# A change to a kernel

A Trainium2 kernel in raw Bass. Each change is traced through the code before it is run; then its result is given, and at the end why.

## The inputs

From the reference program:

~~~python
D_MODEL = 2048
BATCH = 1
SEQ = 256
DEPTH = 1
CHUNK = 64
Q_BLOCK = 128
ROPE_THETA = 500000.0
ROPE_FRACTION = 4
NORM_EPS = 1e-6
ATTN_HEAD_DIM = 128
ATTN_WIDTH = D_MODEL // 2
ATTN_HEADS = ATTN_WIDTH // ATTN_HEAD_DIM
ATTN_KV_HEADS = max(1, ATTN_HEADS // 4)
KV_WIDTH = ATTN_KV_HEADS * ATTN_HEAD_DIM
IDX_HEADS = 8
IDX_HEAD_DIM = 64
TOPK_MAX = 256
RWKV_HEAD_DIM = 64
RWKV_WIDTH = D_MODEL - ATTN_WIDTH
RWKV_HEADS = RWKV_WIDTH // RWKV_HEAD_DIM
DECAY_LORA = 64
ICLR_LORA = 64
GATE_LORA = 64
GN_EPS = 64e-5
MIX_WIDTH = ATTN_WIDTH + RWKV_WIDTH
D_FF = 5632
PROJ_SPLITS = (ATTN_WIDTH, KV_WIDTH, KV_WIDTH,
               IDX_HEADS * IDX_HEAD_DIM, IDX_HEAD_DIM, IDX_HEADS,
               RWKV_WIDTH, RWKV_WIDTH, RWKV_WIDTH,
               DECAY_LORA, ICLR_LORA, GATE_LORA)
PROJ_WIDTH = sum(PROJ_SPLITS)
kernel_name = 'hymba_dsa_rwkv7_macaron_block'
~~~

The reference program's inputs, by name, type and shape:

~~~text
x: float32 [1, 256, 2048]
ffn1_norm: float32 [1, 2048]
ffn1_w_gate: float32 [1, 2048, 5632]
ffn1_w_up: float32 [1, 2048, 5632]
ffn1_w_down: float32 [1, 5632, 2048]
mix_norm: float32 [1, 2048]
w_in: float32 [1, 2048, 5384]
w_out: float32 [1, 2048, 2048]
rwkv_mu_r: float32 [1, 1024]
rwkv_mu_k: float32 [1, 1024]
rwkv_mu_v: float32 [1, 1024]
rwkv_mu_w: float32 [1, 64]
rwkv_mu_a: float32 [1, 64]
rwkv_mu_g: float32 [1, 64]
rwkv_w0: float32 [1, 1024]
rwkv_w2: float32 [1, 64, 1024]
rwkv_a0: float32 [1, 1024]
rwkv_a2: float32 [1, 64, 1024]
rwkv_g2: float32 [1, 64, 1024]
rwkv_k_k: float32 [1, 1024]
rwkv_k_a: float32 [1, 1024]
rwkv_r_k: float32 [1, 16, 64]
rwkv_gn_gain: float32 [1, 1024]
rwkv_gn_bias: float32 [1, 1024]
ffn2_norm: float32 [1, 2048]
ffn2_w_gate: float32 [1, 2048, 5632]
ffn2_w_up: float32 [1, 2048, 5632]
ffn2_w_down: float32 [1, 5632, 2048]
final_norm: float32 [2048]
~~~

## The kernel

This version passes the check below. Parts that the changes do not touch are left out, as marked.

~~~python
from contextlib import ExitStack
import numpy as np
import concourse.bass as bass
from concourse import mybir
F32 = mybir.dt.float32
F32R = mybir.dt.float32r
ALU = mybir.AluOpType
ACT = mybir.ActivationFunctionType
AX = mybir.AxisListType
P = 128
D = 2048
S = 256
TB = S // P
F = 5632
COLS = 512
KD = D // P
KF = F // P
# ... lines 18 to 21 left out
SLOTS = 4
KT = 2
GD = KD // KT
GF = KF // KT
FC = F // COLS
DC = D // COLS
MIX_GROUPS = 11 * GD + DC * GD
# ... lines 29 to 72 left out
def build(nc, a, out):
    with ExitStack() as ctx:
# ... lines 75 to 81 left out
        def sem(name):
            return ctx.enter_context(nc.semaphore(name))
        UNIT = NT * S * 4
        arena = sb("arena", [P, 11 * UNIT // 4])
        xh = sb("xh", [P, KD, S], F32R)
        xl = sb("xl", [P, KD, S], F32R)
# ... lines 88 to 101 left out
        pcol = sb("pcol", [P, P])
        prow2 = sb("prow2", [2, P])
        pcol2 = sb("pcol2", [P, 2])
        squares = sb("squares", [P, TB, DC])
# ... lines 106 to 108 left out
        silu, act = stage[:, 0], stage[:, 1]
        quads = silu.rearrange("p b c -> p (b c)").rearrange("p (q m h j) -> p h m q j", q=4, m=4, h=TB)
        quads_out = silu.rearrange("p b c -> p (b c)").rearrange("p (q r) -> p q r", q=4)
        quads_in = act.rearrange("p b c -> p (b c)").rearrange("p (a r) -> p a r", a=4)
        landed = act.rearrange("p b c -> p (b c)").rearrange("p (a m h j) -> p h m a j", a=4, m=4, h=TB)
        def at(name, shape, where, unit=0, plus=0, dt=F32):
            return nc.alloc_sbuf_tensor_at(name, shape, dt, offset=address[where.name] + unit * UNIT + plus)
        KB = 1024
# ... lines 117 to 136 left out
        rows_of = at("rows_of", [P, TB, P], arena, 5, 4 * KB)
# ... lines 138 to 147 left out
        states = (at("state0", [P, NT, C], arena, 7), at("state1", [P, NT, C], arena, 7, 2 * KB))
        sa = at("sa", [P, RW], arena, 7, 4 * KB)
        hstat = at("hstat", [P, 3, S], arena, 8)
        b_tok = at("b_tok", [P, TB, RW], arena, 8)
        lora_g = at("lora_g", [P, RW], arena, 8, 4 * KB)
        nsys = at("nsys", [P, 1024], arena, 9)
        tinv = at("tinv", [P, 1024], arena, 9, 4 * KB)
        t_plain = at("t_plain", [P, 2 * RH, 32], arena, 9)
        xm = at("xm", [P, 2 * RH, 32], arena, 9, 4 * KB)
# ... lines 157 to 159 left out
        top8 = at("top8", [P, 8], arena, 10, 2 * KB)
        top = [at(f"top{i}", [P, 3 * AH], arena, 10, 2 * KB + 64 + 96 * i) for i in range(TB)]
        packed = at("packed", [P, 2, S], arena, 10, 3 * KB)
        rk = (at("rk0", [P, 4, S], arena, 10), at("rk1", [P, 4, S], stage))
        lora_gs = at("lora_gs", [P, 1, S], arena, 10, 5 * KB)
        lora_wa = at("lora_wa", [P, 1, S], arena, 10, 6 * KB)
        kr = at("kr", [P, 2, S], arena, 10, 6 * KB)
        subst = at("subst", [P, 1024], stage)
        vals = at("vals", [P, TB, S], stage)
        qi = at("qi", [P, 5, S], stage, plus=2 * KB)
        center = at("center", [P, P], stage, plus=7 * KB)
        bx0 = at("bx0", [P, 2 * RH, C], x)
        relu = at("relu", [P, 2, 4, S], arena, 2)
        att = ((at("att00", [P, 4, P], arena, 0), at("att01", [P, 4, S], arena, 0, 2 * KB)),
               (at("att10", [P, 4, P], xh), at("att11", [P, 4, S], xh, plus=2 * KB)))
        diag = ((at("diag00", [P, 4, P], arena, 0, 6 * KB), at("diag01", [P, 4, P], arena, 2, 6 * KB)),
                (at("diag10", [P, 4, P], xh, plus=6 * KB), at("diag11", [P, 4, P], xl, plus=6 * KB)))
        prob_t = ((at("prob_t00", [P, 1, 4, P], arena, 2), at("prob_t01", [P, 2, 4, P], arena, 2, 2 * KB)),
# ... lines 178 to 183 stand in the diff
        widx = sb("widx", [P, TB, IDX_HEADS])
        ka1 = sb("ka1", [P, NT])
        mu1 = sb("mu1", [P, 3 * NT])
# ... lines 187 to 192 stand in the diff
        psB = pb("psB", [P, TB, COLS])
        psT = pb("psT", [P, 2 * COLS])
        psM = pb("psM", [P, 2 * COLS])
        pA, pB = (ps[:, :, :].rearrange("p b c -> p (b c)") for ps in (psA, psB))
        pT, pM = psT[:, :], psM[:, :]
        PER = 2 * GD
        m0 = FC * PER + DC * GF
# ... lines 200 to 207 left out
        x_landed = [sem(f"x_landed{c}") for c in range(DC)]
# ... lines 209 to 214 left out
        xs_turned = sem("xs_turned")
        xh_ready = sem("xh_ready")
        xl_ready = sem("xl_ready")
        silu_ready = sem("silu_ready")
        act_ready = sem("act_ready")
# ... lines 220 to 225 stand in the diff
        gain_landed = sem("gain_landed")
        scaled_act = sem("scaled_act")
        scaled_dve = sem("scaled_dve")
        out_stored = sem("out_stored")
# ... lines 230 to 244 left out
        def load_group(sp, src, base, n, per, j, ncol=COLS):
            g = base + j
            slot = g % SLOTS
            if not (isinstance(n, int) and g + n * per < SLOTS):
# ... lines 249 to 251 left out
        def split_hi(base, n, per, j, ncol=COLS):
# ... lines 253 to 256 left out
            if not (isinstance(n, int) and g + n * per < SLOTS):
                nc.scalar.wait_ge(group_used, n * per + g - SLOTS + 1)
            nc.scalar.copy(whi[:, slot, :, 0:ncol], raw[:, slot, :, 0:ncol]).then_inc(hi_ready, 1)
        def split_lo(base, n, per, j, ncol=COLS):
# ... lines 261 to 263 left out
            if not (isinstance(n, int) and g + n * per < SLOTS):
                nc.vector.wait_ge(group_used, n * per + g - SLOTS + 1)
            nc.vector.tensor_tensor(wlo[:, slot, :, 0:ncol], raw[:, slot, :, 0:ncol],
                                    whi[:, slot, :, 0:ncol].bitcast(F32), ALU.subtract).then_inc(lo_ready, 1)
        def wait_group(base, n, per, j):
            nc.tensor.wait_ge(lo_ready, n * per + base + j + 1)
        def project_tokens(ps, h, l, base, n, per, j, k0, first, last, ncol=COLS):
            wait_group(base, n, per, j)
            slot = (base + j) % SLOTS
            for t in range(KT):
                for tb in range(TB):
                    tok = slice(tb * P, tb * P + P)
                    for p, (lhs, rhs) in enumerate(((h, whi), (h, wlo), (l, whi))):
                        mm = nc.tensor.matmul(ps[:, tb, 0:ncol], lhs[:, k0 + t, tok], rhs[:, slot, t, 0:ncol],
                                              start=(first and t == 0 and p == 0),
                                              stop=(last and t == KT - 1 and p == 2))
            mm.then_inc(group_used, 1)
        def rows(w, k0):
            return w[k0 * P:(k0 + KT) * P, :].rearrange("(t p) n -> p t n", p=P)
        def squares_act(f, c):
            if f == 0:
# ... lines 285 to 292 stand in the diff
        def root_act(f):
            nc.scalar.wait_ge(norm_step, 3 * f + 2)
            nc.scalar.activation(ss[:, f, 0:2], ss[:, f, 0:2], ACT.Sqrt).then_inc(root_ready, 1)
        def mean_dve(f):
            nc.vector.wait_ge(square_ready, TB * DC * (f + 1))
            nc.vector.tensor_reduce(ss[:, f, 0:2], squares[:, :, :], AX.X, ALU.add).then_inc(norm_step, 1)
            nc.vector.wait_ge(norm_step, 3 * f + 1)
            nc.vector.tensor_scalar(ss[:, f, 0:2], ss[:, f, 0:2], 1.0 / D, NORM_EPS, ALU.mult, ALU.add)\
                .then_inc(norm_step, 1)
        def inverse_dve(f):
            nc.vector.wait_ge(root_ready, f + 1)
            nc.vector.reciprocal(rstd[:, f, :], ss[:, f, 0:2]).then_inc(norm_step, 1)
# ... lines 305 to 310 stand in the diff
            return (psT, psM)[c % 2]
        def turn_x(f, c):
            if f == 0:
# ... lines 314 to 322 stand in the diff
            ps = turned_in(f, c)
            for t in range(QK):
                for tb in range(TB):
                    k = c * QK + t
# ... lines 327 to 335 stand in the diff
                g = f * KD + k
                mm = nc.scalar.activation(xh[:, k, :], ps[:, t * S:t * S + S], ACT.Copy, scale=pcol[:, g:g + 1])
# ... lines 338 to 343 stand in the diff
                g = f * KD + k
                mm = nc.vector.scalar_tensor_tensor(xl[:, k, :], ps[:, t * S:t * S + S], pcol[:, g:g + 1],
                                                    xh[:, k, :].bitcast(F32), ALU.mult, ALU.subtract)
            mm.then_inc(xl_ready, 1)
        def quads_store(sp, f, n):
# ... lines 349 to 354 left out
            sp.dma_start(quads_in, quads_dram.rearrange("q i a r -> (q i) a r")).then_inc(quads_landed, 16)
        def turned_tokens(arr, n, tb):
            return arr[:, bass.ds(n * 4, 4), tb * P:tb * P + P].rearrange("p m (a j) -> p m a j", a=4)
        def ffn_load(sp, f, base, w_gate, w_up, w_down):
            def chunk(n):
# ... lines 360 to 365 stand in the diff
                    if j == 2 and not (isinstance(n, int) and n == 0):
                        quads_load(sp, f, n - 1)
                    load_group(sp, rows(w_up, j * KT)[:, :, bass.ds(col, COLS)], base, n, PER, GD + j)
            chunk(0)
            if f == 1:
                sp.dma_start(fgain, a["final_norm"].rearrange("(o d) -> o d", o=1).to_broadcast([P, D]))\
                    .then_inc(gain_landed, 16)
            with sp.Fori(1, FC) as n:
                chunk(n)
            down = base + FC * PER
            def down_half(m, first):
                for j in range(2 * GF):
                    if first and j == 6:
# ... lines 379 to 389 stand in the diff
                if not (isinstance(n, int) and n == 0 and f == 0):
                    nc.scalar.wait_ge(act_ready, n + f * FC)
                if isinstance(n, int) and n == 0:
                    rstd_ready(nc.scalar, 2 * f)
                for tb in range(TB):
                    last = nc.scalar.activation(silu[:, tb, :], psA[:, tb, :], ACT.Silu, scale=rstd[:, 2 * f, tb:tb + 1])
# ... lines 396 to 401 left out
            def chunk(n, first):
                for j in range(PER):
                    if not (first and j < SLOTS):
                        split_hi(base, n, PER, j)
                    if first:
                        first_act(j)
                    if j == GD + SLOTS - 1:
                        if not first:
                            nc.scalar.wait_ge(quads_stored, n * 64 + 64 * f * FC)
                        silu_gate(n)
                    if j == GD + SLOTS and not first:
# ... lines 413 to 415 left out
            with nc.scalar.Fori(2, FC) as n:
                chunk(n, False)
            down = base + FC * PER
            for j in range(SLOTS):
                split_hi(down, 0, 2 * GF, j)
            for j in range(SLOTS, DC * GF):
                split_hi(down, 0, 0, j)
                if j == GD + SLOTS:
# ... lines 424 to 430 stand in the diff
                nc.vector.wait_ge(silu_ready, n + (f * FC + 1))
                nc.vector.wait_ge(group_used, n * PER + (base + PER))
                if not (isinstance(n, int) and n == 0 and f == 0):
                    nc.vector.wait_ge(hl_ready, n + f * FC)
                for tb in range(TB):
                    last = nc.vector.scalar_tensor_tensor(act[:, tb, :], psB[:, tb, :], rstd[:, 2 * f, tb:tb + 1],
                                                          silu[:, tb, :], ALU.mult, ALU.mult)
# ... lines 438 to 443 left out
            def turned_lo(n):
                nc.vector.wait_ge(hh_ready, n + (f * FC + 1))
                for tb in range(TB):
                    last = nc.vector.tensor_tensor(turned_tokens(hl, n, tb), landed[:, tb],
                                                   turned_tokens(hh, n, tb).bitcast(F32), ALU.subtract)
                last.then_inc(hl_ready, 1)
            def chunk(n, first):
                for j in range(PER):
                    if not (first and j < SLOTS):
                        split_lo(base, n, PER, j)
                    if j == SLOTS - 1 and not first:
                        gate_up(n - 1)
                        turn_quads(n - 1)
                    if first:
                        first_dve(j)
                    elif j == GD + SLOTS + 1:
# ... lines 460 to 462 left out
            with nc.vector.Fori(2, FC) as n:
                chunk(n, False)
            down = base + FC * PER
            for j in range(SLOTS):
                split_lo(down, 0, 2 * GF, j)
            gate_up(FC - 1)
            turn_quads(FC - 1)
            for c in range(DC):
                for j in range(GF):
                    if c or j >= SLOTS:
                        split_lo(down, 0, 0, c * GF + j)
                    if not c and j == GD + SLOTS + 1:
# ... lines 475 to 481 stand in the diff
        def add_down(f, down, c):
            nc.vector.wait_ge(group_used, down + (c + 1) * GF)
            ps = (psA, psB)[c % 2]
            nc.vector.scalar_tensor_tensor(x[:, :, c * COLS:(c + 1) * COLS], ps[:, :, :], 0.5,
                                           x[:, :, c * COLS:(c + 1) * COLS], ALU.mult, ALU.add)\
                .then_inc(x_added, 1)
        def gain_dve(c):
            if c == 0:
                nc.vector.wait_ge(gain_landed, 16)
            nc.vector.wait_ge(square_ready, TB * (3 * DC + c + 1))
            cols_ = slice(c * COLS, (c + 1) * COLS)
            tt(x[:, :, cols_], x[:, :, cols_], fgain[:, cols_].unsqueeze(1).to_broadcast([P, TB, COLS]), ALU.mult)\
# ... lines 494 to 498 left out
        def params_dve():
            nc.vector.wait_ge(params_turned, 2)
            nc.vector.tensor_copy(pcol2[:, :], psM[:, P:P + 2])
            nc.vector.tensor_copy(pcol[:, KD:P], psM[:, KD:P]).then_inc(params_ready, 1)
        def ffn_pe(f, base):
            def chunk(n, first):
                if not first:
                    nc.tensor.wait_ge(silu_ready, n + f * FC)
                for j in range(GD):
                    if first and j % 2 == 0:
                        if f == 0:
                            if j == 0:
                                turn_x(0, 0)
                                turn_x(0, 1)
                                turn_x(0, 2)
                        elif j == 2:
                            turn_x(2, 3)
                        nc.tensor.wait_ge(xl_ready, 4 * (2 * f) + j // 2 + 1)
                    project_tokens(psA, xh, xl, base, n, PER, j, j * KT, j == 0, j == GD - 1)
                    if first and f == 0 and j == 1:
                        turn_x(0, 3)
                if not first:
                    nc.tensor.wait_ge(act_ready, n + f * FC)
                elif f == 0:
                    turn_params()
                for j in range(GD):
                    project_tokens(psB, xh, xl, base, n, PER, GD + j, j * KT, j == 0, j == GD - 1)
            chunk(0, True)
            chunk(1, False)
            with nc.tensor.Fori(2, FC) as n:
                chunk(n, False)
            down = base + FC * PER
            nc.tensor.wait_ge(silu_ready, (f + 1) * FC)
            nc.tensor.wait_ge(hl_ready, (f + 1) * FC - 1)
            for c in range(DC):
                if c == 1:
                    nc.tensor.wait_ge(act_ready, (f + 1) * FC)
# ... lines 536 to 543 stand in the diff
                                   j == 0, j == GF - 1)
        FFN_GROUPS = FC * PER + DC * GF
        ki_col, wi_col, rkv_col = 2048, 2112, 2120
        lora_col = rkv_col + 3 * RW
        KI, WI, LORA = 0, 64, 72
# ... lines 549 to 559 left out
        def load_small(sp):
# ... lines 561 to 569 left out
            sp.wait_ge(x_added, DC)
            sp.dma_start(lora_w[0:64, :], a["rwkv_w2"]).then_inc(lora_landed, 16)
            sp.dma_start(lora_w[64:P, :], a["rwkv_a2"]).then_inc(lora_landed, 16)
        def load_in(sp, g0, g1):
            for g in range(g0, g1):
                c, j = g // GD, g % GD
# ... lines 576 to 581 stand in the diff
            for c in range(DC):
                sp.dma_start(x_dram[c], x[:, :, c * COLS:(c + 1) * COLS]).then_inc(x_stored, 16)
        def reload_x(sp):
            sp.wait_ge(x_stored, 16 * DC)
            full(sp, "ys", NCHUNK - 1)
            for c in range(DC):
# ... lines 588 to 591 left out
        def mix_load(sp):
# ... lines 593 to 598 left out
            load_out(sp, 2, DC * GD)
        def mix_pool(pool):
            full(pool, "kn", 0)
            stored(pool, "kn", 0)
# ... lines 603 to 606 left out
        def project_channels(ps, cts, base, n, per, j, k0, first, last):
            slot = (base + j) % SLOTS
            for i, ct in enumerate(cts):
                for t in range(KT):
                    for p, (w, h) in enumerate(((whi, xh), (wlo, xh), (whi, xl))):
                        mm = nc.tensor.matmul(ps[:, i * S:(i + 1) * S], w[:, slot, t, ct * P:(ct + 1) * P],
                                              h[:, k0 + t, :], start=(first and t == 0 and p == 0 and i % 2 == 0),
                                              stop=(last and t == KT - 1 and p == 2), skip_group_check=True)
            return mm
        def project_small_tokens(ps, at, step, col, width, base, j, k0, first, last):
            slot = (base + j) % SLOTS
            for t in range(KT):
                for tb in range(TB):
                    tok = slice(tb * P, tb * P + P)
                    for p, (h, w) in enumerate(((xh, whi), (xh, wlo), (xl, whi))):
                        mm = nc.tensor.matmul(ps[:, at + tb * step:at + tb * step + width], h[:, k0 + t, tok],
                                              w[:, slot, t, col:col + width],
                                              start=(first and t == 0 and p == 0 and tb == 0),
                                              stop=(last and t == KT - 1 and p == 2), skip_group_check=True)
            return mm
        def win_small():
            for j in range(GD):
                if j % 2 == 0:
                    if j == 2:
                        turn_x(1, 3)
                    nc.tensor.wait_ge(xl_ready, 4 + j // 2 + 1)
                project_tokens(psA, xh, xl, m0, 0, 0, j, j * KT, j == 0, j == GD - 1, SMALL)
        def spread_scale():
            T.wait_ge(rows_ready, 3)
            ps = fill("scale", 0)
# ... lines 637 to 669 left out
        def small_out():
# ... lines 671 to 673 left out
            for tb in range(TB):
                row = rstd[:, 1, tb:tb + 1]
                nc.scalar.activation(small_tok[:, tb, 0:64], psA[:, tb, KI:KI + 64], ACT.Copy, scale=row)
                nc.scalar.activation(small_tok[:, tb, 64:128], psA[:, tb, KI:KI + 64], ACT.Copy, scale=row)
                nc.scalar.activation(small_tok[:, tb, 128:320], psA[:, tb, LORA:LORA + 192], ACT.Copy, scale=row)
                last = nc.scalar.activation(widx[:, tb, :], psA[:, tb, WI:WI + IDX_HEADS], ACT.Copy,
                                            scale=widx_scale[:, tb:tb + 1])
            last.then_inc(in_read, 1)
        def scaled(out, tiles_):
            n = out.shape[1]
            return tt(out, tiles_, token_scale[:, :].unsqueeze(1).to_broadcast([P, n, S]), ALU.mult)
        def in_out(c):
            ps = (pA, pB)[c % 2]
            nc.vector.wait_ge(group_used, m0 + (c + 1) * GD)
            if c == 1:
                stored(nc.vector, "scale", 0)
# ... lines 690 to 694 left out
        def values_out():
# ... lines 696 to 698 left out
            for tb in range(TB):
                if tb == TB - 1:
                    need(A, "kr_out")
                last = A.activation(vals[:, tb, :], tiles(ps)[:, 2 + tb, :], ACT.Copy, scale=rstd[:, 1, tb:tb + 1])
# ... lines 703 to 728 left out
        rounds = [("scale", 0, T_), ("small", 0, M_), ("z", 0, T_), ("za", 0, M_), ("z", 1, T_), ("za", 1, M_),
# ... lines 730 to 737 left out
                  ("g", 1, M_), ("qk", 0, T_), ("qk", 1, M_), ("pt", 0, T_), ("pt", 1, M_), ("qk", 2, M_), ("pv", 0, T_),
                  ("qk", 3, M_), ("pt", 2, T_), ("pt", 3, M_), ("pv", 1, T_)]
        pair = {(name, i): ps for name, i, ps in rounds}
        number = {(name, i): n for n, (name, i, ps) in enumerate(rounds)}
        before = {name: sum(pair[other] == pair[name] and number[other] < number[name] for other in number)
                  for name in number}
# ... lines 744 to 754 left out
        def stored(eng, name, i):
            eng.wait_ge(round_read[pair[name, i]], before[name, i] + 1)
# ... lines 757 to 782 left out
        V, A, T = nc.vector, nc.scalar, nc.tensor
# ... lines 784 to 788 left out
        def vread(ins, name, i):
            read(ins, name, i)
            stored(nc.vector, name, i)
# ... lines 792 to 794 left out
        def aread(ins, name, i):
            read(ins, name, i)
            stored(nc.scalar, name, i)
        def head_rows(h):
            return slice(64 * (h % 2), 64 * (h % 2) + 64)
        def rope(arr, swap_buf, cosv, sinv, rows_, nt, mask, tag):
            vdone(V.stream_shuffle(swap_buf, arr, mask), tag + "_swapped")
            cb = cosv.unsqueeze(1).to_broadcast([rows_, nt, S])
            sb_ = sinv.unsqueeze(1).to_broadcast([rows_, nt, S])
            vdone(tt(swap_buf, swap_buf, sb_, ALU.mult), tag + "_sin")
            vdone(tt(arr, arr, cb, ALU.mult), tag + "_cos")
            vdone(tt(arr, arr, swap_buf, ALU.add), tag + "_roped")
# ... lines 807 to 832 left out
        def scores_dve(n):
# ... lines 834 to 836 left out
            stored(V, "idx", n)
            for m in range(4):
                h = 4 * i + m
                src = relu[:, n % 2, 2 * (h % 2) + (h % 4) // 2, 0:nk]
                if h == 0:
                    step = V.tensor_scalar(sc, src, widx[:, tb, 0:1], None, ALU.mult)
                else:
                    step = V.scalar_tensor_tensor(sc, src, widx[:, tb, h:h + 1], sc, ALU.mult, ALU.add)
# ... lines 845 to 848 left out
        def top_dve(tb, i0, i1):
# ... lines 850 to 853 left out
            if i1 == TOPK // 8:
                vdone(V.tensor_scalar(sc, sc, TAKEN, OFF, ALU.not_equal, ALU.mult), f"bias{tb}")
        def logits_dve(gr, tb):
# ... lines 857 to 860 left out
            vread(V.scalar_tensor_tensor(logits[:, :, :], ps[:, 0:4 * nk].rearrange("p (h k) -> p h k", k=nk),
                                         att_scale[:, tb:tb + 1], score[:, tb, 0:nk].unsqueeze(1).to_broadcast([P, 4, nk]),
                                         ALU.mult, ALU.add), "qk", n)
# ... lines 864 to 877 left out
        def diagonals_act(gr, tb):
            n = 2 * gr + tb
            need(A, f"recip{n}")
            for h in range(4):
                g = 2 * AH + 4 * gr + h
                last = A.activation(diag[gr][tb][:, h, :], ident, ACT.Copy, scale=top[tb][:, g:g + 1])
# ... lines 884 to 889 left out
        def by_block(arr):
            return arr.rearrange("p h (b q) -> p b h q", q=P)
        def attended(gr):
            return PAIRS[pair["pv", gr]].rearrange("p (b h q) -> p b h q", h=4, q=P)
        def attended_hi(gr):
            full(A, "pv", gr)
            adone(A.copy(by_block(mix_hi_at[0][:, 4 * gr:4 * gr + 4, :]), attended(gr)), f"att_hi{gr}")
        def attended_lo(gr):
            need(V, f"att_hi{gr}")
            step = tt(by_block(mix_lo_at[0][:, 4 * gr:4 * gr + 4, :]), attended(gr),
                      by_block(mix_hi_at[0][:, 4 * gr:4 * gr + 4, :]).bitcast(F32), ALU.subtract)
            vread(step, "pv", gr)
# ... lines 902 to 918 left out
        def attend_pe(gr):
            ps = fill("pv", gr)
            for tb in range(TB):
                stored(T, "pt", 2 * gr + tb)
# ... lines 923 to 927 left out
        def col(name, t):
            c = 3 * KD + NT * _CHANNELS.index("rwkv_" + name) + t
            return pcol[:, c:c + 1]
        def cols(name):
            c = 3 * KD + NT * _CHANNELS.index("rwkv_" + name)
            return pcol[:, c:c + NT]
        def chunks(arr):
            return arr[:, :, :].rearrange("p t (c s) -> p (t c) s", s=C)
        def lerp(arr, t0, n, tag, mus, rows_=P):
            part = arr[0:rows_, t0:t0 + n, :]
            diff = temp[0:rows_, 0:n, :]
            tt(diff[:, :, 1:S], part[:, :, 0:S - 1], part[:, :, 1:S], ALU.subtract)
            vdone(V.tensor_scalar(diff[:, :, 0:1], part[:, :, 0:1], -1.0, None, ALU.mult), tag + "_d")
            for t in range(n):
                last = V.scalar_tensor_tensor(part[:, t, :], diff[:, t, :], mus(t0 + t), part[:, t, :],
                                              ALU.mult, ALU.add)
            vdone(last, tag)
        def shifted(c):
            arr, name = ((k, "k"), (v, "v"), (r, "r"))[(c - 1) // 2]
            return arr, name, 4 * ((c - 1) % 2)
        def shift_act(c):
            arr, name, t0 = shifted(c)
            need(A, ("temp_zero", "k0", "k1", "v0", "v1", "r0")[c - 1])
            A.wait_ge(in_read, c + 1)
            for t in range(4):
                last = A.activation(temp[:, t, 1:S], arr[:, t0 + t, 0:S - 1], ACT.Copy, scale=col("mu_" + name, t0 + t))
            done(last, f"shift{c}")
        def lerp_dve(c):
            arr, name, t0 = shifted(c)
            need(V, f"shift{c}")
            m = NT * ("r", "k", "v").index(name) + t0
            for t in range(4):
                last = V.scalar_tensor_tensor(arr[:, t0 + t, :], arr[:, t0 + t, :], mu1[:, m + t:m + t + 1],
                                              temp[:, t, :], ALU.mult, ALU.add)
            vdone(last, f"{name}{(c - 1) % 2}")
        def mask_dve(name, i, dst, m):
            ps = full(V, name, i)
            vread(tt(dst[:, RH * i:RH * i + RH, :], ps[:, :].rearrange("p (j a) -> p j a", a=C),
                     mask2[:, m * C:(m + 1) * C].unsqueeze(1).to_broadcast([P, RH, C]), ALU.mult), name, i)
        def substitute(q0, q1):
            tv = tinv[:, :].rearrange("p (t s) -> p t s", s=32)
            nv = nsys[:, :].rearrange("p (t s) -> p s t", s=32)
            if q0 == 0:
                V.wait_ge(t_one, 1)
                stored(V, "sys", 0)
            for i in range(q0, q1):
# ... lines 974 to 977 left out
                tt(tmp, nv[:, i, i + 1:32].unsqueeze(2).to_broadcast(shape),
                   tv[:, i, 0:i + 1].unsqueeze(1).to_broadcast(shape), ALU.mult).then_inc(multiplied, 1)
# ... lines 980 to 986 left out
        def scan_state(c):
# ... lines 988 to 991 left out
            if c == 0:
                vread(tt(new[:, :, :], s3, ends, ALU.mult), "st", 0)
# ... lines 994 to 1204 left out
        def win_act():
# ... lines 1206 to 1260 left out
            A.wait_ge(x_stored, 16 * DC)
# ... lines 1262 to 1404 left out
        def bonus_dve(i):
            ps = full(V, "bonus", i)
            half = slice(4 * i, 4 * i + 4)
            vread(tt(bonus[:, half, :], tiles(ps), v[:, half, :], ALU.mult), "bonus", i)
        def normalised_dve(i):
            half = slice(4 * i, 4 * i + 4)
            ps = full(V, "vb", i)
            stored(V, "mean", i)
            vread(tt(y[:, half, :], y[:, half, :], tiles(ps), ALU.mult), "vb", i)
            need(V, "biased")
            vdone(tt(y[:, half, :], y[:, half, :], bonus[:, half, :], ALU.add), f"y_bonus{i}")
        def gated_dve(i):
            half = slice(4 * i, 4 * i + 4)
            ps = full(V, "g", i)
            vread(tt(y[:, half, :], y[:, half, :], tiles(ps), ALU.mult), "g", i)
        def rwkv_hi(i):
            half = slice(4 * i, 4 * i + 4)
            stored(A, "g", i)
            adone(A.copy(mix_hi_at[1][:, half, :], y[:, half, :]), f"mix_hi{i}")
        def rwkv_lo(i):
            half = slice(4 * i, 4 * i + 4)
            need(V, f"mix_hi{i}")
            vdone(tt(mix_lo_at[1][:, half, :], y[:, half, :], mix_hi_at[1][:, half, :].bitcast(F32),
                     ALU.subtract), f"mix_lo{i}")
# ... lines 1429 to 1471 left out
        def systems(name, arr, with_, blocks=(0, 1)):
            for blk in blocks:
                ps = fill(name, blk)
                for t in range(NT):
                    for par in range(2):
                        hs = slice(64 * par, 64 * par + 64)
                        for half in range(2):
                            c = 2 * blk + half
                            at = (par * NT + t) * C
                            mm = T.matmul(ps[64 * half:64 * half + 64, at:at + C], arr[hs, t, c * C:(c + 1) * C],
# ... lines 1482 to 1495 left out
        def turn_system():
            for i in range(2):
                stored(T, "b0", i)
# ... lines 1499 to 1521 left out
        def combine_first():
            stored(T, "plain", 0)
# ... lines 1524 to 1530 left out
        def combine_second():
            stored(T, "m1", 0)
            stored(T, "inv", 0)
# ... lines 1534 to 1557 left out
        def scan_sa_pe(c):
# ... lines 1559 to 1561 left out
            if c == 1:
                stored(T, "st", 0)
# ... lines 1564 to 1571 left out
        def scan_state_pe(c):
            half, blk = c % 2, c // 2
            hs = slice(64 * half, 64 * half + 64)
            if c:
                stored(T, "sa", c)
# ... lines 1577 to 1587 left out
        def scan_y_pe(c):
            half, blk = c % 2, c // 2
            hs = slice(64 * half, 64 * half + 64)
            if c:
                stored(T, "sa", c)
# ... lines 1593 to 1608 left out
        def win_pe():
# ... lines 1610 to 1642 left out
            for i in range(2):
                stored(T, "vt", i)
                stored(T, "k0", i)
# ... lines 1646 to 1658 left out
            stored(T, "m2", 0)
            for i in range(2):
                stored(T, "akv", i)
                stored(T, "at", i)
# ... lines 1663 to 1666 left out
            for i in range(2):
                stored(T, "bt", i)
                stored(T, "kt", i)
                stored(T, "sa0", i)
# ... lines 1671 to 1674 left out
            for i in range(2):
                stored(T, "gt", i)
# ... lines 1677 to 1691 left out
            for i in range(2):
                stored(T, "b1", i)
                stored(T, "k1", i)
# ... lines 1695 to 1712 left out
            for c in range(NCHUNK):
                stored(T, "ys", c)
# ... lines 1715 to 1733 left out
        def out_group(g):
            c, part, j = out_order[g]
            seen = [h for h in range(DC * GD) if out_order[h][0] == c]
            project_tokens((psA, psB)[c % 2], mix_hi_at[part], mix_lo_at[part], w0_out, 0, 0, g, j * KT,
                           g == seen[0], g == seen[-1])
        def out_pe():
            for g in range(DC * GD):
# ... lines 1741 to 1758 left out
                if g == 8:
                    stored(T, "pv", 0)
# ... lines 1761 to 1764 left out
                if g == 12:
                    attend_pe(1)
                    stored(T, "pv", 1)
                if g == 16:
# ... lines 1769 to 1784 stand in the diff
                V.wait_ge(x_back, 16 * DC)
                xc = x[:, :, c * COLS:(c + 1) * COLS]
                tt(xc, (psA, psB)[c % 2][:, :, :], xc, ALU.add).then_inc(x_added, 1)
            for g in range(15, DC * GD):
# ... lines 1789 to 1796 stand in the diff
            x_lo(2, 2)
            add(DC - 1)
            split_lo(base2, 0, PER, 3)
        def mix_load_all(sp):
            mix_load(sp)
        def mix_act():
# ... lines 1803 to 1805 left out
            x_hi(1, 3)
# ... lines 1807 to 1813 left out
        def mix_dve():
            for j in range(SLOTS - 1):
                split_lo(m0, 0, 0, j, SMALL)
            add_down(0, FC * PER, DC - 1)
            split_lo(m0, 0, 0, SLOTS - 1, SMALL)
            split_lo(m0, 0, 0, SLOTS, SMALL)
            x_lo(1, 3)
# ... lines 1821 to 1826 left out
            V.scalar_tensor_tensor(widx_scale[:, :], rstd[:, 1, :], IDX_SCALE, rstd[:, 1, :], ALU.mult, ALU.mult)\
                .then_inc(rows_ready, 1)
            V.tensor_scalar(att_scale[:, :], rstd[:, 1, :], ATT_SCALE, None, ALU.mult).then_inc(rows_ready, 1)
# ... lines 1830 to 1835 left out
        added_before_down = [0, 2 * DC]
# ... lines 1837 to 1840 left out
        def _(sp):
            xv = a["x"].rearrange("(b p) d -> p b d", p=P)
            for c in range(DC):
# ... lines 1844 to 1853 left out
            sp.wait_ge(out_stored, 16 * DC)
        @block.gpsimd
        def _(pool):
            n = KD
            for name in ("mix_norm", "ffn2_norm"):
                pool.dma_start(prow[n:n + KD, :], a[name].rearrange("(k p) -> k p", p=P)).then_inc(const_landed, 16)
                n += KD
# ... lines 1861 to 1868 left out
        def _(act):
            act.dma_start(consts[:, 0:P], a["consts"][:, 0:P]).then_inc(first_landed, 16)
            act.dma_start(prow[0:KD, :], a["ffn1_norm"].rearrange("(k p) -> k p", p=P)).then_inc(first_landed, 16)
# ... lines 1872 to 1876 left out
            x_hi(0, 0)
            split_hi(0, 0, PER, 0)
            x_hi(0, 1)
            split_hi(0, 0, PER, 1)
            split_hi(0, 0, PER, 2)
            x_hi(0, 2)
            split_hi(0, 0, PER, 3)
            x_hi(0, 3)
            ffn_act(0, 0, squares_first)
            mix_act()
            for j in range(SLOTS):
                split_hi(base2, 0, PER, j)
                if j == 1:
                    x_hi(2, 2)
            def squares_last(j):
                if j == SLOTS + 1:
                    x_hi(2, 3)
# ... lines 1894 to 1901 left out
            for c in (1, 3):
                act.wait_ge(gained, c + 1)
                for tb in range(TB):
                    xc = x[:, tb, c * COLS:(c + 1) * COLS]
                    last = nc.scalar.activation(xc, xc, ACT.Copy, scale=rstd[:, 3, tb:tb + 1])
                last.then_inc(scaled_act, 1)
        @block.vector
        def _(dve):
            dve.wait_ge(params_turned, 1)
            nc.vector.tensor_copy(pcol[:, 0:KD], psM[:, 0:KD]).then_inc(params_ready, 1)
            x_lo(0, 0)
            split_lo(0, 0, PER, 0)
            x_lo(0, 1)
            split_lo(0, 0, PER, 1)
            split_lo(0, 0, PER, 2)
            x_lo(0, 2)
            split_lo(0, 0, PER, 3)
            x_lo(0, 3)
# ... lines 1920 to 1928 left out
            def mean_second(j):
                if j == SLOTS + 1:
                    x_lo(2, 3)
# ... lines 1932 to 1937 left out
            add_down(1, base2 + FC * PER, DC - 1)
            mean_dve(3)
            gain_dve(DC - 1)
            inverse_dve(3)
            rstd_ready(dve, 3)
            dve.wait_ge(gained, DC)
            for c in (0, 2):
                for tb in range(TB):
                    xc = x[:, tb, c * COLS:(c + 1) * COLS]
                    last = nc.vector.tensor_scalar(xc, xc, rstd[:, 3, tb:tb + 1], None, ALU.mult)
                last.then_inc(scaled_dve, 1)
        @block.tensor
        def _(pe):
            pe.wait_ge(first_landed, 32)
            nc.tensor.transpose(psM[:, 0:KD], prow[0:KD, :], ident[0:KD, 0:KD]).then_inc(params_turned, 1)
# ... lines 1953 to 1966 left out
def kernel(**inputs):
# ... lines 1968 to 1973 left out
    for name, v in inputs.items():
        v = _np.ascontiguousarray(v)
        arrays[f"in_{name}"] = v
        args[name] = nc.dram_tensor(f"in_{name}", v.shape, _mybir.dt.from_np(v.dtype), kind="ExternalInput").ap()
    out = nc.dram_tensor("out", (1, S, D), F32, kind="ExternalOutput").ap()
# ... lines 1979 to 1981 left out
~~~

## The check

Each version is built for the chip and then run in the instruction-level simulator with its race detector on. The run must end, and the outputs must be finite and agree with the reference within bounds. A version can fail by a data race, a semaphore race, a deadlock, NaN or inf, wrong values, a read of memory that it has not written, or a refusal by the build. The simulator fills memory that was never written with NaN and refuses most reads of bytes that still belong to an earlier tile.

## Change 1, to the kernel above

~~~diff
--- before.py
+++ after.py
@@ -178,6 +178,8 @@
                   (at("prob_t10", [P, 1, 4, P], xl), at("prob_t11", [P, 2, 4, P], xl, plus=2 * KB)))
         mix_hi_at = (at("mix_hi0", [P, NT, S], arena, 5, dt=F32R), at("mix_hi1", [P, NT, S], arena, 6, dt=F32R))
         mix_lo_at = (at("mix_lo0", [P, NT, S], arena, 7, dt=F32R), at("mix_lo1", [P, NT, S], arena, 8, dt=F32R))
+        xq = [(at(f"xq{c}", [P, TB, COLS], arena, (1, 3, 4)[c]), at(f"xr{c}", [P, 1024], arena, (1, 3, 4)[c], 4 * KB))
+              for c in range(DC - 1)]
         token_scale = sb("token_scale", [P, S])
         widx_scale = sb("widx_scale", [P, TB])
         att_scale = sb("att_scale", [P, TB])
@@ -187,6 +189,7 @@
         pend = sb("pend", [P, NT * NCHUNK, 1])
         x_dram = nc.dram_tensor("x_dram", [DC, P, TB, COLS], F32, kind="Internal").ap()
         quads_dram = nc.dram_tensor("quads_dram", [4, 32, 4, 256], F32, kind="Internal").ap()
+        xq_dram = nc.dram_tensor("xq_dram", [2, DC, 4, 32, TB, 4, 128], F32, kind="Internal").ap()
         n_dram = nc.dram_tensor("n_dram", [4, 2 * RH, 32, 32], F32, kind="Internal").ap()
         t_dram = nc.dram_tensor("t_dram", [2, 4, 2 * RH, 32, 32], F32, kind="Internal").ap()
         psA = pb("psA", [P, TB, COLS])
@@ -220,6 +223,9 @@
         quads_ready = sem("quads_ready")
         quads_stored = sem("quads_stored")
         quads_landed = sem("quads_landed")
+        xq_ready = sem("xq_ready")
+        xq_stored = [sem(f"xq_stored{c}") for c in range(DC - 1)]
+        xq_landed = [sem(f"xq_landed{c}") for c in range(DC - 1)]
         hh_ready = sem("hh_ready")
         hl_ready = sem("hl_ready")
         x_added = sem("x_added")
@@ -285,8 +291,11 @@
                 nc.scalar.wait_ge(x_landed[c], 16)
             else:
                 nc.scalar.wait_ge(x_added, DC * (f - 1) + c + 1)
+            if f == 2 and c == 0:
+                stored(nc.scalar, "pv", 1)
             for tb in range(TB):
-                nc.scalar.activation(silu[:, tb, :], x[:, tb, c * COLS:(c + 1) * COLS], ACT.Square,
+                dump = psT[:, tb * COLS:(tb + 1) * COLS] if f else silu[:, tb, :]
+                nc.scalar.activation(dump, x[:, tb, c * COLS:(c + 1) * COLS], ACT.Square,
                                      accum_out=squares[:, tb, c:c + 1]).then_inc(square_ready, 1)
                 nc.scalar.wait_ge(square_ready, TB * (DC * f + c) + tb + 1)
         HALF = D // 2
@@ -305,6 +314,38 @@
         def rstd_ready(eng, f):
             eng.wait_ge(norm_step, 3 * f + 3)
         QK = 4
+        def xq_number(f, c):
+            return (DC - 1) * (f - 1) + c
+        def xq_tiles(f, c):
+            if f == 1:
+                return silu, act.rearrange("p b c -> p (b c)")
+            return xq[c][0][:, :, :], xq[c][1][:, :]
+        def turn_x_quads(f, c):
+            V = nc.vector
+            V.wait_ge(x_added, DC * (f - 1) + c + 1)
+            if f == 1 and c:
+                V.wait_ge(xq_landed[c - 1], 16)
+            into = xq_tiles(f, c)[0].rearrange("p b c -> p (b c)").rearrange("p (q h m j) -> p h m q j", q=4, m=4, h=TB)
+            for tb in range(TB):
+                last = V.transpose(into[:, tb], x[:, tb, c * COLS:(c + 1) * COLS])
+            last.then_inc(xq_ready, 1)
+        def xq_store(sp, f, c):
+            n = xq_number(f, c)
+            sp.wait_ge(xq_ready, n + 1)
+            out_of = xq_tiles(f, c)[0].rearrange("p b c -> p (b c)").rearrange("p (q h r) -> p q h r", q=4, h=TB)
+            for a_ in range(4):
+                for tb in range(TB):
+                    sp.dma_start(xq_dram[f - 1, c].rearrange("q i h a r -> a h i q r")[a_, tb],
+                                 out_of[32 * a_:32 * a_ + 32, :, tb]).then_inc(xq_stored[c], 16)
+        def xq_load(sp, f, c):
+            if f == 1 and c:
+                sp.wait_ge(xl_ready, DC * f + c)
+            sp.wait_ge(xq_stored[c], 128 * f)
+            sp.dma_start(xq_tiles(f, c)[1], xq_dram[f - 1, c].rearrange("q i h a r -> (q i) (h a r)")).then_inc(xq_landed[c], 16)
+        def x_quad(f, c, t):
+            return xq_tiles(f, c)[1].rearrange("p (b m j) -> p m b j", m=4, j=32)[:, t]
+        def by_quad(arr, k):
+            return arr[:, k, :].rearrange("p (b j) -> p b j", j=32)
         def turned_in(f, c):
             if f == 0 and c >= 2:
                 return (psB[:, :, :].rearrange("p b c -> p (b c)"), psT)[c - 2]
@@ -314,9 +355,7 @@
                 nc.tensor.wait_ge(x_landed[c], 16)
             else:
                 nc.tensor.wait_ge(x_added, DC * (f - 1) + c + 1)
-            if f:
-                nc.tensor.wait_ge(xl_ready, DC * f + c - 1)
-            elif c == 3:
+            if f == 0 and c == 3:
                 nc.tensor.wait_ge(xl_ready, 1)
             if f == 0 and c == 1:
                 nc.tensor.wait_ge(params_ready, 1)
@@ -327,9 +366,17 @@
                     mm = nc.tensor.transpose(ps[:, t * S + tb * P:t * S + tb * P + P], x[:, tb, k * P:k * P + P], ident)
             mm.then_inc(xs_turned, 1)
         def x_hi(f, c):
-            nc.scalar.wait_ge(xs_turned, DC * f + c + 1)
             if c == 0:
                 nc.scalar.wait_ge(params_ready, 1 + (f > 0))
+            if f and c < DC - 1:
+                nc.scalar.wait_ge(xq_landed[c], 16 * f)
+                for t in range(QK):
+                    k = c * QK + t
+                    g = f * KD + k
+                    mm = nc.scalar.activation(by_quad(xh, k), x_quad(f, c, t), ACT.Copy, scale=pcol[:, g:g + 1])
+                mm.then_inc(xh_ready, 1)
+                return
+            nc.scalar.wait_ge(xs_turned, DC + f if f else c + 1)
             ps = turned_in(f, c)
             for t in range(QK):
                 k = c * QK + t
@@ -338,6 +385,14 @@
             mm.then_inc(xh_ready, 1)
         def x_lo(f, c):
             nc.vector.wait_ge(xh_ready, DC * f + c + 1)
+            if f and c < DC - 1:
+                for t in range(QK):
+                    k = c * QK + t
+                    g = f * KD + k
+                    mm = nc.vector.scalar_tensor_tensor(by_quad(xl, k), x_quad(f, c, t), pcol[:, g:g + 1],
+                                                        by_quad(xh, k).bitcast(F32), ALU.mult, ALU.subtract)
+                mm.then_inc(xl_ready, 1)
+                return
             ps = turned_in(f, c)
             for t in range(QK):
                 k = c * QK + t
@@ -360,6 +415,8 @@
                 col = n * COLS
                 for j in range(SLOTS if f == 0 and isinstance(n, int) else 0, GD):
                     load_group(sp, rows(w_gate, j * KT)[:, :, bass.ds(col, COLS)], base, n, PER, j)
+                    if f == 1 and isinstance(n, int) and n == 0 and j == 2:
+                        xq_load(sp, 2, 2)
                     if j == 6 and not (isinstance(n, int) and n == 0):
                         quads_store(sp, f, n - 1)
                 for j in range(GD):
@@ -379,11 +436,22 @@
                         quads_store(sp, f, FC - 1)
                     if first and j == 10:
                         quads_load(sp, f, FC - 1)
+                    if f == 0 and first and j == GF + 8:
+                        xq_store(sp, 1, 0)
+                    if f == 0 and first and j == GF + 12:
+                        xq_load(sp, 1, 0)
+                    if f == 0 and not first and j % GF == 8:
+                        xq_store(sp, 1, 1 + j // GF)
+                    if f == 0 and not first and j % GF == 12:
+                        xq_load(sp, 1, 1 + j // GF)
                     col = (2 * m + j // GF) * COLS
                     load_group(sp, rows(w_down, (j % GF) * KT)[:, :, bass.ds(col, COLS)], down, m, 2 * GF, j)
             down_half(0, True)
-            with sp.Fori(1, DC // 2) as m:
-                down_half(m, False)
+            if f == 0:
+                down_half(1, False)
+            else:
+                with sp.Fori(1, DC // 2) as m:
+                    down_half(m, False)
         def ffn_act(f, base, first_act):
             def silu_gate(n):
                 nc.scalar.wait_ge(group_used, n * PER + (base + GD))
@@ -424,7 +492,7 @@
                     turned_hi(FC - 1)
                 if j > GF and j % GF == 2 * SLOTS - 1:
                     squares_act(2 * f + 1, j // GF - 1)
-                if f == 0 and j > GF and j % GF == 3 * SLOTS:
+                if f == 0 and j > GF and j % GF == 3 * SLOTS + 2:
                     x_hi(1, j // GF - 1)
         def ffn_dve(f, base, first_dve):
             def gate_up(n):
@@ -475,7 +543,9 @@
                         turned_lo(FC - 1)
                     if c and j == SLOTS - 1:
                         add_down(f, down, c - 1)
-                    if f == 0 and c and j == 3 * SLOTS + 1:
+                    if f == 0 and c and j == SLOTS:
+                        turn_x_quads(1, c - 1)
+                    if f == 0 and c and j == 3 * SLOTS + 3:
                         x_lo(1, c - 1)
                     if f == 1 and c and j == 3 * SLOTS - 1:
                         gain_dve(c - 1)
@@ -536,8 +606,6 @@
                 if c >= 2:
                     nc.tensor.wait_ge(x_added, added_before_down[f] + c - 1)
                 for j in range(GF):
-                    if f == 0 and c and j == 2 * SLOTS:
-                        turn_x(1, c - 1)
                     if c == 0 and j == (KF - 4) // KT:
                         nc.tensor.wait_ge(hl_ready, (f + 1) * FC)
                     project_tokens((psA, psB)[c % 2], hh, hl, down, 0, 0, c * GF + j, j * KT,
@@ -576,6 +644,10 @@
                 load_group(sp, in_rows(j * KT, in_col[c], in_col[c] + COLS), m0 + c * GD, 0, 0, j)
         def load_out(sp, g0, g1):
             for g in range(g0, g1):
+                if g in (21, 24, 31):
+                    xq_store(sp, 2, (21, 24, 31).index(g))
+                if g in (25, 28):
+                    xq_load(sp, 2, (25, 28).index(g))
                 c, part, j = out_order[g]
                 load_group(sp, rows(a["w_out"], (4 * part + j) * KT)[:, :, c * COLS:(c + 1) * COLS], w0_out, 0, 0, g)
         def spill_x(sp):
@@ -1769,16 +1841,14 @@
                     T.wait_ge(x_added, DC + 1)
                 if g == 24:
                     T.wait_ge(x_added, DC + 2)
-                if g in (18, 22, 30):
-                    turn_x(2, (18, 22, 30).index(g))
                 out_group(g)
         def out_act():
             for g in range(15, DC * GD):
                 split_hi(w0_out, 0, 0, g)
                 if g in (19, 23, 31):
                     squares_act(2, (19, 23, 31).index(g))
-                if g in (21, 25):
-                    x_hi(2, (21, 25).index(g))
+                if g in (23, 26):
+                    x_hi(2, (23, 26).index(g))
         def out_dve():
             def add(c):
                 V.wait_ge(group_used, w0_out + (14, 16, 24, 32)[c])
@@ -1789,8 +1859,9 @@
                 split_lo(w0_out, 0, 0, g)
                 if g in (17, 19, 27):
                     add((17, 19, 27).index(g))
-                if g in (22, 26):
-                    x_lo(2, (22, 26).index(g))
+                    turn_x_quads(2, (17, 19, 27).index(g))
+                if g in (24, 26):
+                    x_lo(2, (24, 26).index(g))
             split_lo(base2, 0, PER, 0)
             split_lo(base2, 0, PER, 1)
             split_lo(base2, 0, PER, 2)
~~~

### Trace

1. Hunks in diff order.
 - Allocations: `xq[c]`, 4 KiB at offset 0 and 4 KiB at +4 KiB of arena units 1, 3, 4.
 - DRAM `xq_dram`.
 - Seven semaphores: `xq_ready`, `xq_stored[0..2]`, `xq_landed[0..2]`.
 - `squares_act`: for f >= 1 the dump moves from `silu` to `psT`; a `stored(..., "pv", 1)` wait at f=2, c=0.
 - New helpers `turn_x_quads`, `xq_store`, `xq_load`, `x_quad`, `by_quad`.
 - `turn_x`: the `xl_ready` wait goes for f > 0.
 - `x_hi`/`x_lo`: new paths for f > 0, c < 3; the `xs_turned` count becomes `DC + f`.
 - `ffn_load`: `xq_load(sp, 2, 2)`; stores and loads in `down_half`; f=0 unrolled.
 - `ffn_act`, `ffn_dve`, `ffn_pe`: positions move, `turn_x(1, c-1)` goes.
 - `load_out`, `out_pe`, `out_act`, `out_dve`: the same for f=2.

2. Sizes. UNIT = 8*256*4 = 8192 bytes. `[P, TB, COLS]` is 4096 bytes and `[P, 1024]` is 4096, so each pair fills one unit. They are placed by offset, so SBUF does not grow. Seven semaphores are added.

3. Layout. The transpose output view is `p (q h m j) -> p h m q j`; `into[:, tb]` is [P, 4, 4, 32] against a 512-column slice of x with column m*128+q*32+i. A 32x32 block transpose gives out[32a+i, m, q, j] = x[32a+j, m*128+q*32+i]. The Trainium skill's VectorE page says the DVE transposes independent 32x32 blocks, which is what is used. The byte order is (q, h, m, j), and `xq_store` reads it as `(q h r)` with r=(m, j), writing [i, q, r] into `"a h i q r"[a_, tb]`: shapes [32, 4, 128] on both sides. The load gives partition q*32+i, free (h a m j). `x_quad` with b=(h a)=8 picks m=t and yields [P, 8, 32], token h*128+a*32+j. `by_quad` splits 256 tokens as 8 by 32 in that order. Values agree, and all 4*2 stores cover every element of `xq_dram[f-1, c]`.

4. Store and load counts. Eight DMAs at +16 give 128, and the load waits `128 * f`: 128, then 256. Can a partial sum pass? For f=1 only the eight can contribute, and 128 needs all of them; f=2 likewise reaches 256 only with all sixteen. Closed by `sp.wait_ge(xq_stored[c], 128 * f)`. `xq_landed` is 16 then 32, matched by `16 * f`.

5. f=1 on SP. GF=22. `down_half(0)`: store 0 before group 30, load 0 before group 34. `down_half(1, False)`: j=8, 12, 30, 34, thus groups 52, 56, 74, 78 for c=1, 2. With m=1, per=44, a multiple of 4, so the slots agree. DVE turns c=0, 1, 2 after splits 26, 48, 70; SP has then loaded groups through 29, 51, 73. Act's `x_hi` comes after splits 36, 58, 80, DVE's `x_lo` after 37, 59, 81, each past the load issue. No engine waits for a group SP holds back.

6. Is `silu` free at `turn_x_quads(1, 0)`? `turned_lo(FC-1)` earlier on DVE waits `hh_ready`, behind Act's read of the landed quads, behind `quads_landed`, behind the store. For c=1, 2 the line `V.wait_ge(xq_landed[c - 1], 16)` puts the previous store's read of `silu` before the rewrite.

7. Is `act` free for `xq_load(1, c)`? For c=0, `xq_ready` comes from DVE after its last landed read. For c=1, 2 `sp.wait_ge(xl_ready, DC * f + c)` waits 5, 6, meaning `x_lo(1, 0)` and `x_lo(1, 1)`; x_lo itself waits `xh_ready`, so Act's read is included. Closed.

8. The stage aliases of the mixer (`rk1`, `subst`, `vals`, `qi`, `center`) now follow live `act` data until `x_lo(1, 2)`. That read precedes `add_down(0, ..., 3)` on DVE, so anything behind `x_added` 4 is ordered. The writer of `center` (bytes 7 to 7.5 KiB) is in left-out lines; nothing printed shows it early.

9. Removed PE turns. They ordered the overwriting of xh after PE's gate reads. Now `x_hi(1, 0)` waits `xq_landed[0]`, behind `x_added` 1, behind `group_used` of down+22, later on PE than every gate and up matmul. For f=2, `add(0)` waits w0_out+14, past `attend_pe(1)` at g=12, after which PE no longer reads the aliases in xh and xl. Closed.

10. `turn_x` without its `xl_ready` wait. `turn_x(1, 3)` writes `psM`; the last reader was `params_dve`. PE waits `xl_ready` 5 at j=0, which DVE raises after `params_dve`. `turn_x(2, 3)` also writes `psM`; the last round there is `("pt", 3)`, and `attend_pe(1)` has `stored(T, "pt", 2 * gr + tb)`. `xs_turned` is 4 after f=0, then 5 and 6, equal to `DC + f`.

11. `psT` as dump. Act may write fp32 to PSUM, per the Trainium skill's PSUM page; the halves are 512 fp32, one bank each. f=1: old readers belong to `x_hi(0, 3)`/`x_lo(0, 3)`; Act waits `x_added`, raised later on DVE. The next PE writer is the "scale" round, behind `rows_ready` 3, behind rstd 1, which needs all squares. f=2: `stored(nc.scalar, "pv", 1)` waits for the read of the last T round. DVE makes that read before PE passes g=12, so no cycle. After that PE no longer uses `psT`; consecutive dumps on Act are separated by the `square_ready` wait.

12. f=2 arena use. `turn_x_quads(2, 0)` follows `add(0)`. Output columns c=0 need both parts of the mixer within the first 14 groups, so attention and RWKV results have been consumed; only mix_hi/mix_lo at units 5 to 8 remain live, disjoint from 1, 3, 4. The names in units 1, 3, 4 are left out, but all feed those results.

13. f=2 waits. DVE turns at g=17, 19, 27; SP stores before loading 21, 24, 31. Act `x_hi(2, 0)` after split 23 needs the load issued before group 25: SP needs slot reuse of groups 20 and 21 at most, and DVE reaches split 23 before its own wait at 24. `x_hi(2, 1)` at 26 needs SP past group 27, whose slot held 23, already split. PE's waits at 16 and 24 ask for x_added 5 and 6, raised at DVE 17 and 19; `add` 0 and 1 need 14 and 16 groups only. No cycle.

14. c=2: the load follows base2 group 2; `x_hi(2, 2)` sits after split 1, `x_lo(2, 2)` after `split_lo` 2, and Act makes split 2 after x_hi. The load depends on DVE g=27 only. Later `hh` writes over the arena follow quads turned on DVE after `x_lo(2, 2)`. Closed.

15. Weighing. No fault was met. The riskiest access is DMA rewriting `act` during the f=1 down phase, closed by `sp.wait_ge(xl_ready, DC * f + c)`; the residue is the left-out writers of stage and arena units 1, 3, 4. The forecast is a pass.

Verdict before the run: it passes the check (chance of passing: 77 in 100).

### Result

The version passed the check.

## Why change 1 passed

A near version failed with a semaphore race:

~~~text
SemaphoreRace: SP (I-994) waits for semaphore $130 xq_stored >= 512, which can be met by SP (I-964) (incremented it to 400), SP (I-965) (incremented it to 416), SP (I-966) (incremented it to 432), SP (I-967) (incremented it to 448), SP (I-968) (incremented it to 464), SP (I-969) (incremented it to 480), SP (I-970) (incremented it to 496), SP (I-971) (incremented it to 512) and also by SP (I-982) (incremented it to 528), SP (I-983) (incremented it to 544), SP (I-984) (incremented it to 560), SP (I-985) (incremented it to 576), SP (I-986) (incremented it to 592), SP (I-987) (incremented it to 608), SP (I-988) (incremented it to 624), SP (I-989) (incremented it to 640): on hardware the wait may [cut]
~~~

From that version to this one:

~~~diff
--- before.py
+++ after.py
@@ -225,6 +225,6 @@
         quads_landed = sem("quads_landed")
         xq_ready = sem("xq_ready")
-        xq_stored = sem("xq_stored")
-        xq_landed = sem("xq_landed")
+        xq_stored = [sem(f"xq_stored{c}") for c in range(DC - 1)]
+        xq_landed = [sem(f"xq_landed{c}") for c in range(DC - 1)]
         hh_ready = sem("hh_ready")
         hl_ready = sem("hl_ready")
@@ -325,5 +325,5 @@
             V.wait_ge(x_added, DC * (f - 1) + c + 1)
             if f == 1 and c:
-                V.wait_ge(xq_landed, 16 * xq_number(f, c))
+                V.wait_ge(xq_landed[c - 1], 16)
             into = xq_tiles(f, c)[0].rearrange("p b c -> p (b c)").rearrange("p (q h m j) -> p h m q j", q=4, m=4, h=TB)
             for tb in range(TB):
@@ -337,11 +337,10 @@
                 for tb in range(TB):
                     sp.dma_start(xq_dram[f - 1, c].rearrange("q i h a r -> a h i q r")[a_, tb],
-                                 out_of[32 * a_:32 * a_ + 32, :, tb]).then_inc(xq_stored, 16)
+                                 out_of[32 * a_:32 * a_ + 32, :, tb]).then_inc(xq_stored[c], 16)
         def xq_load(sp, f, c):
-            n = xq_number(f, c)
             if f == 1 and c:
                 sp.wait_ge(xl_ready, DC * f + c)
-            sp.wait_ge(xq_stored, 128 * (n + 1))
-            sp.dma_start(xq_tiles(f, c)[1], xq_dram[f - 1, c].rearrange("q i h a r -> (q i) (h a r)")).then_inc(xq_landed, 16)
+            sp.wait_ge(xq_stored[c], 128 * f)
+            sp.dma_start(xq_tiles(f, c)[1], xq_dram[f - 1, c].rearrange("q i h a r -> (q i) (h a r)")).then_inc(xq_landed[c], 16)
         def x_quad(f, c, t):
             return xq_tiles(f, c)[1].rearrange("p (b m j) -> p m b j", m=4, j=32)[:, t]
@@ -371,5 +370,5 @@
                 nc.scalar.wait_ge(params_ready, 1 + (f > 0))
             if f and c < DC - 1:
-                nc.scalar.wait_ge(xq_landed, 16 * (xq_number(f, c) + 1))
+                nc.scalar.wait_ge(xq_landed[c], 16 * f)
                 for t in range(QK):
                     k = c * QK + t
~~~

The easiest place to break is the f=2 sequence in `load_out`. At g=21 SP issues `xq_store(sp, 2, 0)`, at g=24 `xq_store(sp, 2, 1)`, and only at g=25 `xq_load(sp, 2, 0)`. Two batches of eight DMAs can thus be in flight when the load waits.

With one `xq_stored`, that wait was 128 * (3 + 1) = 512. The message names the increments to 400 through 512, the eight stores of chunk 0, and those to 528 through 640, the eight of chunk 1. Early completions of chunk 1 could fill the count while chunk 0 is still landing.

This version counts per chunk: `.then_inc(xq_stored[c], 16)` and `sp.wait_ge(xq_stored[c], 128 * f)`. On `xq_stored[0]` the value 256 needs all eight f=1 stores and all eight f=2 stores; chunk 1 cannot add to it. The f=1 batch was already complete at the wait for 128.

The rule is in the message and in the Trainium skill's DMA page: two DMAs in flight that share a semaphore can satisfy a wait for the first too early.

`xq_landed` was split in the same way. The message does not name it; a race on the shared form is likely.

On a chip. No chip run of this version is shown, and a pass in the simulator leaves that open.

The trace in hindsight. Step 4 decided it: it asked whether a partial sum can pass and closed that on the per-chunk count, though it did not set the stores at 21 and 24 before the load at 25. Step 15 ranked the rewrite of `act` above this place.

Step 13 is false in "need 14 and 16 groups only": `out_dve` also prints `V.wait_ge(x_back, 16 * DC)`. That reload hangs on earlier stores and the "ys" round, so no cycle follows. Step 14 is too narrow in "depends on DVE g=27 only": SP issues that load after `load_group` of base2 group 2, and that call waits for its slot to be freed by an earlier group. DVE frees it before `x_lo(2, 2)`, so no cycle follows there either.

Steps 8, 12 and 14 rested on left-out lines: the writers of the stage aliases, `out_order` with the owners of units 1, 3 and 4, and the address of `hh`. The pass settles these doubts for the simulator.

To carry over. When a change stages several DMA batches through one counting semaphore, list the issue order of stores and waits: if a later batch is issued before the wait on an earlier one, and nothing else orders its increments after that earlier batch's completion, a wait for the earlier batch's count alone can be met too early: give each batch its own semaphore, wait for the total of all batches in flight, or put the wait before the later batch is issued.
